# A change to a kernel

A Trainium2 kernel in raw Bass. Each change is traced through the code before it is run; then its result is given, and at the end why.

## The inputs

From the reference program:

~~~python
D_MODEL = 1024
BATCH = 1
SEQ = 256
DEPTH = 2
DEC_BATCH = 1
DEC_SEQ = 32
PAST_LEN = 256
CHUNK = 64
BLOCK = 16
GLA_HEADS = 4
GLA_DK = 48
GLA_DV = 96
GLA_GATE_RANK = 16
GLA_TAU = 16.0
HG_HEADS = 4
HG_DK = 64
HG_DV = 96
RG_WIDTH = 256
RG_BLOCKS = 4
RG_BLOCK_DIM = RG_WIDTH // RG_BLOCKS
RG_CONV = 4
RG_C = 8.0
MIX_WIDTH = GLA_HEADS * GLA_DV + HG_HEADS * HG_DV + RG_WIDTH
MEM_LEN = 256
XA_HEADS = 4
XA_DH = D_MODEL // XA_HEADS
D_FF = 2816
N_EXPERTS = 8
TOP_K = 2
N_DENSE = (DEPTH + 1) // 2
N_MOE = DEPTH // 2
EPS = 1e-6
IN_SIZES = (GLA_HEADS * GLA_DK, GLA_HEADS * GLA_DK, GLA_HEADS * GLA_DV, GLA_HEADS * GLA_DV, GLA_GATE_RANK,
            HG_HEADS * HG_DK, HG_HEADS * HG_DK, HG_HEADS * HG_DV, HG_HEADS * HG_DV,
            RG_WIDTH, RG_WIDTH)
IN_WIDTH = sum(IN_SIZES)
kernel_name = 'hymba_gla_hgrn2_rglru_stream_step'
~~~

The reference program's inputs, by name, type and shape:

~~~text
x_prompt: float32 [1, 256, 1024]
x_sample: float32 [1, 32, 1024]
state_gla: float32 [2, 1, 4, 48, 96]
state_hgrn: float32 [2, 1, 4, 64, 96]
state_rglru: float32 [2, 1, 256]
state_conv: float32 [2, 1, 3, 256]
cache_mem_k: float32 [2, 1, 256, 4, 256]
cache_mem_v: float32 [2, 1, 256, 4, 256]
mem_prompt: float32 [1, 256, 1024]
norm_mix: float32 [2, 1024]
norm_xattn: float32 [2, 1024]
norm_ffn: float32 [2, 1024]
norm_mem: float32 [2, 1024]
norm_final: float32 [1024]
w_in: float32 [2, 1024, 2960]
gla_wa2: float32 [2, 16, 192]
gla_ba: float32 [2, 192]
gla_onorm: float32 [2, 384]
hg_lb: float32 [2, 256]
hg_onorm: float32 [2, 384]
rg_conv_w: float32 [2, 4, 256]
rg_conv_b: float32 [2, 256]
rg_wr: float32 [2, 4, 64, 64]
rg_br: float32 [2, 256]
rg_wi: float32 [2, 4, 64, 64]
rg_bi: float32 [2, 256]
rg_lambda: float32 [2, 256]
w_out: float32 [2, 1024, 1024]
xa_wq: float32 [2, 1024, 1024]
xa_wk: float32 [2, 1024, 1024]
xa_wv: float32 [2, 1024, 1024]
xa_wo: float32 [2, 1024, 1024]
ffd_w1: float32 [1, 1024, 2816]
ffd_w3: float32 [1, 1024, 2816]
ffd_w2: float32 [1, 2816, 1024]
moe_router: float32 [1, 1024, 8]
moe_w1: float32 [1, 8, 1024, 2816]
moe_w3: float32 [1, 8, 1024, 2816]
moe_w2: float32 [1, 8, 2816, 1024]
~~~

## The kernel

This version passes the check below. Parts that the changes do not touch are left out, as marked.

~~~python
from contextlib import ExitStack
import numpy as np
import concourse.bass as bass
from concourse import mybir
F32 = mybir.dt.float32
F32R = mybir.dt.float32r
I32 = mybir.dt.int32
U32 = mybir.dt.uint32
ALU = mybir.AluOpType
ACT = mybir.ActivationFunctionType
AX = mybir.AxisListType
P = 128
D = 1024
KD = D // P
TP, TS = 256, 32
T = TP + TS
TILES = [(0, 128), (128, 128), (256, 32)]
LAYERS = 2
DK_G, DK_H, DV = 48, 64, 96
HEADS = 8
# ... lines 21 to 24 left out
MEM = 256
DFF = 2816
FT = DFF // P
STEPS = FT // 2
NE = 8
EPS = 1e-6
CH = 32
# ... lines 32 to 37 left out
SLOT = 2048
RING = 11
DSLOTS = 3
UNITS_E = 3 * STEPS
SPLITS = 3
WIDE = DFF // 512
# ... lines 44 to 53 left out
def dense_units():
    units = []
# ... lines 56 to 104 left out
def layer_program(nc, x_prompt, x_sample, state_gla, state_hgrn, state_rglru, state_conv, cache_mem_k, cache_mem_v,
# ... lines 106 to 110 left out
    units = dense_units()
    at = {}
    rows_y = nc.dram_tensor("moe_rows", [2 * T + C, D], F32, kind="Internal").ap()
    with ExitStack() as ctx:
# ... lines 115 to 117 left out
        def over(name, shape, offset, dt=F32R):
            return nc.alloc_sbuf_tensor_at(name, shape, dt, offset=offset)
        def sem(name):
            return ctx.enter_context(nc.semaphore(name))
        def view(base, off, *dims):
            n = int(np.prod(dims))
            flat = base[:, off:off + n]
            if len(dims) == 1:
                return flat
            names = " ".join("abcd"[i] for i in range(len(dims)))
            return flat.rearrange(f"p ({names}) -> p {names}", **{"abcd"[i]: dims[i] for i in range(1, len(dims))})
        ring = sb("ring", [P, RING * SLOT])
# ... lines 130 to 135 left out
        low = sb("low", [P, 9792])
# ... lines 137 to 156 left out
        ps = ctx.enter_context(nc.psum_tensor("ps", [P, 8, 512], F32))
        UP = DSLOTS * SLOT
# ... lines 159 to 175 left out
        pt = view(ring, UP + 11008, 8, T)
        prob = view(ring, UP + 13312, 3, 4, MEM)
        xtok = view(ring, UP, 3, D)
        mtok = view(ring, UP + 6912, 2, D)
        msq = view(ring, UP + 8960, D)
        stage = view(ring, UP + 6144, P)
        stage2 = view(ring, UP + 6272, P)
        prod = view(ring, UP + 12672, 2, T)
        v_tok = view(low, 0, 3, HEADS * DV)
        o_t = view(low, 2304, HEADS, T)
        a_comp = view(low, 2304, 2, 3, 4, CH)
        kd_tok = view(low, 2304 + 768, 3, 512)
        gate = view(low, 4608, HEADS, T)
        la = view(low, 6912, 2, T)
# ... lines 190 to 222 left out
        hg_hi = over("hg_hi", [P, KD, C], at["low"] + 4 * 3072)
        hg_lo = over("hg_lo", [P, KD, C], at["low"] + 4 * 3840)
        a_hi = over("a_hi", [P, 4, C], at["low"] + 4 * 8256)
        a_lo = over("a_lo", [P, 4, C], at["low"] + 4 * 8640)
        h_hi = over("h_hi", [P, KD, T], at["low"])
        xa_lo = over("xa_lo", [P, KD, T], at["hT"])
        ffn_lo = over("ffn_lo", [P, KD, T], at["ring"] + 4 * (UP + 13312))
        ox_hi = over("ox_hi", [P, KD, T], at["low"] + 4 * 2304)
        ox_lo = over("ox_lo", [P, KD, T], at["hT"])
        ff_hi = over("ff_hi", [P, FT, T], at["ring"] + 4 * UP)
        ff_lo = over("ff_lo", [P, FT, T], at["ring"] + 4 * (UP + FT * T))
        dw_hi = [over("dw_hi0", [P, SLOT], at["low"] + 4 * 4608), over("dw_hi1", [P, SLOT], at["low"] + 4 * 7488)]
        mg_hi = over("mg_hi", [P, KD, MEM], at["low"] + 4 * 7488)
# ... lines 236 to 241 stand in the diff
        y_hi = over("y_hi", [P, D], at["low"] + 4 * 3072)
        y_lo = over("y_lo", [P, D], at["low"] + 4 * 4096)
        acc01 = over("acc01", [P, 2, D], at["sq"], F32)
        acc2 = over("acc2", [P, D], at["xT"], F32)
        gain = over("gain", [P, D], at["xT"] + 4 * D, F32)
        xg = over("xg", [P, KD, T], at["kp"], F32)
        acc = [acc01[:, 0, :], acc01[:, 1, :], acc2[0:TS, :]]
        c_mix, c_xa, c_ff, c_mem, c_fin = 0, 16, 32, 48, 64
        c_lb, c_cb, c_br, c_bi, c_lam, c_cw, c_h0, c_c0 = 72, 76, 80, 84, 88, 92, 108, 112
        v_kA, v_kB, v_fb, v_sp, v_br, v_bi, v_ms = 0, 4, 8, 12, 16, 20, 24
        unit_in = [sem(f"unit_in{i}") for i in range(DSLOTS)]
# ... lines 253 to 299 left out
        qdec_ready = sem("qdec_ready")
# ... lines 301 to 307 left out
        mix_ready = sem("mix_ready")
# ... lines 309 to 336 left out
        rs_step = sem("rs_step")
        rs_ready = sem("rs_ready")
        out_ready = sem("out_ready")
        selT_ready = sem("selT_ready")
        ring_free = sem("ring_free")
# ... lines 342 to 347 stand in the diff
        h1_silu = sem("h1_silu")
        ff_hi_done = sem("ff_hi_done")
        ff_split = sem("ff_split")
        w2_half = sem("w2_half")
        kv_stored = sem("kv_stored")
# ... lines 353 to 372 left out
        for key, l, a, b in units:
            if key == "in":
                tag, m = {RX: ("rx", 2), RGT: ("rgt", 2), HF: ("hf", 2), HQ: ("hq", 2)}.get(a, (None, 0))
# ... lines 376 to 378 left out
                elif tag is None:
                    tag, m = ("v", 3) if GV <= a < GR or HI <= a < HGT else ("gate", 2)
                unit_last.append(last_of(tag, m))
            elif key in ("wk", "wv"):
                unit_last.append(last_of("kv", 2))
# ... lines 384 to 391 left out
            else:
                unit_last.append(CHUNK_NO["dn", a])
        landed, total = [], [0] * DSLOTS
        for n, (key, l, a, b) in enumerate(units):
            total[n % DSLOTS] += 32 if key == "out" else 16
# ... lines 397 to 403 stand in the diff
        NORMED = {0: 0, 3: KD, 5: 2 * KD, 6: 3 * KD}
        def unit_used(eng, n):
            key, l, a, b = units[n]
            if key == "w2" and b == 0:
                eng.wait_ge(w2_half, a + 1)
# ... lines 409 to 417 stand in the diff
        unit_of = {what: u for u, what in enumerate(of_unit)}
        up_done = {(kind, b): unit_of[kind, b, 1 if b < WIDE else 0] for kind in range(2) for b in range(BLOCKS)}
        def moe_slot(u):
            return (u + DSLOTS) % RING
        def as_kind(base, off, kind, b):
            if kind == 2:
# ... lines 424 to 426 left out
        def _(sp):
# ... lines 428 to 430 left out
            mats = {"in": w_in, "wk": xa_wk, "wv": xa_wv, "wq": xa_wq, "wo": xa_wo, "w1": ffd_w1, "w3": ffd_w3}
            qk_of = {("in", l, HF): l for l in range(LAYERS)}
            for n, (key, l, a, b) in enumerate(units):
                if n == 2:
                    sp.dma_start(mtok[:, :, :], mem_prompt[0].rearrange("(t p) d -> p t d", p=P)).then_inc(mem_in, 16)
                if (key, l, a) in qk_of:
# ... lines 437 to 440 left out
                    for i, off in enumerate((GQ, GK)):
# ... lines 442 to 445 left out
                if n >= DSLOTS:
                    unit_used(sp, n - DSLOTS)
                arrived = unit_in[n % DSLOTS]
                if key == "out":
                    sp.dma_start(slot(n, 10, P)[0:DV, 0:8, :],
                                 w_out[l][0:HEADS * DV, a:b].rearrange("(k p) n -> p k n", p=DV)).then_inc(arrived, 16)
                    sp.dma_start(slot(n, 10, P)[:, 8:10, :],
                                 w_out[l][HEADS * DV:, a:b].rearrange(by_feature, p=P)).then_inc(arrived, 16)
                elif key == "w2":
                    sp.dma_start(slot(n, STEPS, P),
                                 ffd_w2[0][STEPS * P * b:STEPS * P * (b + 1), P * a:P * a + P].rearrange(
                                     by_feature, p=P)).then_inc(arrived, 16)
                else:
                    sp.dma_start(slot(n, KD, b - a),
                                 mats[key][l][:, a:b].rearrange(by_feature, p=P)).then_inc(arrived, 16)
            def load(it, e, u, first=False):
                kind, s, half = of_unit[u]
                if u >= RING or not first:
                    sp.wait_ge(lo_done, it * UNITS_E + u - RING + 1)
                elif moe_slot(u) < DSLOTS:
# ... lines 466 to 468 left out
                dst = as_kind(ring, moe_slot(u) * SLOT, kind, s)
                if kind == 2:
                    src = moe_w2[0, bass.ds(e, 1), 256 * s:256 * s + 256, :].rearrange(
                        "e (k p) n -> p (e k) n", p=P)
                else:
                    w = moe_w3 if kind else moe_w1
                    rows_ = slice(512 * half, 512 * half + 512) if s < WIDE else slice(0, D)
                    src = w[0, bass.ds(e, 1), rows_, 512 * s:min(512 * s + 512, DFF)].rearrange(
# ... lines 477 to 497 left out
        def _(pool):
# ... lines 499 to 532 left out
            for l in range(LAYERS):
# ... lines 534 to 552 left out
                pool.wait_ge(act_emptied, emptied("kv", 16 * l + 7))
                pool.dma_start(mem_k_p[l, 0].rearrange("(t p) h d -> p t (h d)", p=P), kp[:, :, :]).then_inc(kv_stored, 16)
                def store_values():
                    pool.wait_ge(act_emptied, emptied("kv", 16 * l + 15))
# ... lines 557 to 604 left out
        def _(pe):
            state = {"c": 0, "u": 0, "m": 0}
            def mm(out, lhsT, rhs, first, last):
                return nc.tensor.matmul(out, lhsT, rhs, start=first, stop=last)
# ... lines 609 to 619 left out
            def next_unit(*dims):
                n = state["u"]
                state["u"] += 1
                pe.wait_ge(unit_in[n % DSLOTS], landed[n])
                return slot(n, *dims)
# ... lines 625 to 631 left out
            def next_split_unit(*dims):
                n, m = state["u"], state["m"]
                assert SPLIT_UNITS[m] == n
                state["u"] += 1
                state["m"] += 1
                pe.wait_ge(dw_split, m + 1)
                return view(hi_place(n, m), 0, *dims), view(dw_lo, (n % DSLOTS) * SLOT, *dims)
            def split_mm(out, xh, xl, wh, wl, first, last):
                mm(out, xh, wh, first, False)
                mm(out, xh, wl, False, False)
                return mm(out, xl, wh, False, last)
            def project_split(tag, w, m0, act_hi, act_lo, wait_tile=None):
                b = open_bank(tag)
                for k in range(KD):
                    if wait_tile is not None:
# ... lines 647 to 696 left out
            def kv_unit(j0, n):
                for j in range(j0, j0 + n):
                    if j % 2 == 0:
                        state["kvw"] = next_split_unit(KD, 256)
                    wh, wl = state["kvw"]
# ... lines 702 to 712 left out
            def turn_h(n):
                t_, g_ = TURNED[n]
                t0_, rows_ = TILES[t_]
# ... lines 716 to 721 left out
            for l in range(LAYERS):
# ... lines 723 to 792 left out
                for t, (t0, rows) in enumerate(TILES):
# ... lines 794 to 801 left out
                for c in range(NCH):
# ... lines 803 to 805 left out
                    for h in range(HEADS):
                        p0, pr = 64 * (h % 2), h // 2
                        last = mm(ps[p0:p0 + 64, 4 + c % 4, DV * pr:DV * pr + DV],
                                  kd_tok[r0:r0 + CH, tile, P * pr + p0:P * pr + p0 + 64],
                                  v_tok[r0:r0 + CH, tile, DV * h:DV * h + DV], True, True)
# ... lines 811 to 816 left out
                pe.wait_ge(qdec_ready, l + 1)
                for g in range(2):
# ... lines 819 to 821 left out
                    for h in range(4 * g, 4 * g + 4):
                        for t, (t0, rows) in enumerate(TILES):
                            mm(ps[0:DV, 4 + h % 4, t0:t0 + rows], v_tok[0:rows, t, DV * h:DV * h + DV],
                               a_full[0:rows, t, h // 2, h % 2, 0:rows], t == 0, False)
                    for c in range(NCH):
                        for h in range(4 * g, 4 * g + 4):
                            p0, pr = 64 * (h % 2), h // 2
                            s = s_all[p0:p0 + 64, c, pr, :] if c < 8 else s_init[p0:p0 + 64, pr, :]
                            last = mm(ps[0:DV, 4 + h % 4, CH * c:CH * c + CH], s, ql_t[p0:p0 + 64, pr, CH * c:CH * c + CH],
                                      False, c == NCH - 1)
                            if c == NCH - 1:
                                last.then_inc(o_ready, 1)
                for h in range(HEADS):
                    if h == 4:
                        kv_unit(13, 1)
                    pe.wait_ge(osq_ready, 8 * l + h + 1)
                    b = open_bank("oss")
# ... lines 839 to 852 stand in the diff
                        pe.wait_ge(cache_in, 32 * (l + 1))
                    for t in range(2):
                        for q4 in range(2):
                            b_ = open_bank("kt")
                            for j_ in range(4):
                                d_ = 4 * q4 + j_
# ... lines 859 to 861 left out
                for i in range(4):
                    w = next_split_unit(KD, 256)
                    for j in range(2):
                        project_split("wq", w, P * j, h_hi, xa_lo, norm_tile(3 * l + 1) if i == j == 0 else None)
# ... lines 866 to 870 left out
                def scores(t):
                    t0, rows = TILES[t]
                    keys = kts if t == 2 else ktp
                    for h in range(4):
# ... lines 875 to 879 left out
                        for j in range(2):
                            last = mm(ps[0:rows, bank, MEM * (h % 2):MEM * (h % 2) + MEM], qx[:, 2 * h + j, t0:t0 + rows],
# ... lines 882 to 900 left out
                for d in range(KD):
# ... lines 902 to 905 left out
                    for m in range(2):
                        mm(ps[:, b, 0:TP], vp[:, m, P * d:P * d + P], pt[:, 2 * h + m, 0:TP], m == 0, m == 1)
                    for m in range(2):
                        last = mm(ps[:, b, TP:T], vs[:, m, P * d:P * d + P], pt[:, 2 * h + m, TP:T], m == 0, m == 1)
# ... lines 910 to 923 left out
                if l == 0:
# ... lines 925 to 933 left out
                    for d in range(KD):
                        b = open_bank("dn")
                        for half in range(2):
                            wh, wl = next_split_unit(STEPS, P)
# ... lines 938 to 1000 left out
            def expert(it, last_one):
                def parts(kind, s, half=0):
# ... lines 1003 to 1006 left out
                def up(kind, b, half=0):
                    if kind == half == 0 and b:
                        pe.wait_ge(silu_ready, it * BLOCKS + b)
                    wh, wl = parts(kind, b, half)
# ... lines 1011 to 1024 left out
                def down(s):
# ... lines 1026 to 1028 left out
                    wh, wl = parts(2, s)
# ... lines 1030 to 1066 left out
                down(STEPS - 3)
                turn(WIDE)
                down(STEPS - 2)
                down(STEPS - 1)
# ... lines 1071 to 1074 left out
            for half in range(2):
                pe.wait_ge(y_hi_done, half + 1)
                for t, (t0, rows) in enumerate(TILES):
                    mm(ps[0:rows, (0, 4, 6)[t] + half, :], selT[0:C, t0:t0 + rows], y_hi[0:C, 512 * half:512 * half + 512],
                       True, False)
            for t, (t0, rows) in enumerate(TILES):
                for half in range(2):
                    pe.wait_ge(y_lo_done, half + 1)
                    last = mm(ps[0:rows, (0, 4, 6)[t] + half, :], selT[0:C, t0:t0 + rows],
# ... lines 1084 to 1086 left out
        def _(act):
# ... lines 1088 to 1099 left out
                return c % 4
            def f(out, in_, func, **kw):
                return nc.scalar.activation(out, in_, func, **kw)
            def unit_hi(count=1):
                for _ in range(count):
                    m = st["m"]
# ... lines 1106 to 1114 stand in the diff
                    unit_hi(before.get(d, 0))
                    wait_tile(d)
                    if i in SPLIT_NORM:
                        f(h_hi[:, d, :], xT[:, d, :], ACT.Copy, scale=par[:, gains + d:gains + d + 1]
                          ).then_inc(h_hi_done, 1)
                    f(sq[:, d, :], xT[:, d, :], ACT.Square).then_inc(squares_ready, 1)
                unit_hi(before.get(KD, 0))
                act.wait_ge(ssq_ready, i + 1)
                link(f(rstd[:, :], ps[:, 7, 0:T], ACT.Ln, scale=1.0 / D, bias=epsc[:, 0:1]))
                f(rstd[:, :], rstd[:, :], ACT.Exp, scale=-0.5).then_inc(rstd_ready, 1)
            def added(tag, n0):
                return lambda d: act.wait_ge(dve_emptied, emptied(tag, n0 + d))
# ... lines 1127 to 1144 left out
            act.dma_start(stage2[0:8, 0:DV], gla_onorm.rearrange("l (h v) -> (l h) v", v=DV)).then_inc(params_in, 16)
            act.dma_start(stage2[8:16, 0:DV], hg_onorm.rearrange("l (h v) -> (l h) v", v=DV)).then_inc(params_in, 16)
# ... lines 1147 to 1150 left out
            for l in range(LAYERS):
                norm(3 * l, added("dn", 0) if l else lambda d: act.wait_ge(resid_done, 1),
# ... lines 1153 to 1157 left out
                for j in range(2):
                    b = take("rx")
                    if l:
                        act.wait_ge(qdec_ready, l)
                    f(xc[:, j, 3:3 + TP], ps[:, b, 0:TP], ACT.Copy)
                    f(xc[:, j, 6 + TP:6 + TP + TS], ps[:, b, TP:T], ACT.Copy).then_inc(act_emptied, 1)
# ... lines 1164 to 1166 left out
                for j in range(2):
                    b = take("q")
                    f(q_t[:, j, :], ps[:, b, 0:T], ACT.Copy, scale=float(DK_G) ** -0.5).then_inc(act_emptied, 1)
                for j in range(2):
                    b = take("k")
                    f(k_t[:, j, :], ps[:, b, 0:T], ACT.Copy).then_inc(act_emptied, 1)
# ... lines 1173 to 1185 left out
                if l == 0:
                    for t in range(2):
                        for g in range(2):
                            b = take("mem")
                            f(memT[:, 4 * g:4 * g + 4, P * t:P * t + P],
                              ps[:, b, :].rearrange("p (j m) -> p j m", m=P), ACT.Copy).then_inc(act_emptied, 1)
# ... lines 1192 to 1198 left out
                f(gaT[0:RANK, :], ps[0:RANK, b, 0:T], ACT.Copy).then_inc(act_emptied, 1)
                def gate_copy(h):
                    b_ = take("gate")
                    f(gate[0:DV, h, :], ps[0:DV, b_, 0:T], ACT.Copy).then_inc(act_emptied, 1)
# ... lines 1203 to 1208 left out
                f(tn[:, :, :], la[:, :, :], ACT.Tanh, scale=-1.0).then_inc(tn_ready, 1)
                def value_copy(n):
                    for t, (t0, rows) in enumerate(TILES):
                        b_ = take("v")
                        f(v_tok[0:rows, t, 192 * n:192 * n + 192], ps[0:rows, b_, 0:192], ACT.Copy).then_inc(act_emptied, 1)
                def kv_copy(j0, n):
                    for j in range(j0, j0 + n):
                        b_ = take("kv")
                        dst = kp if j < 8 else vp
                        o = 256 * (j % 8 // 2)
                        f(dst[:, j % 2, o:o + 256], ps[:, b_, 0:256], ACT.Copy).then_inc(act_emptied, 1)
                        if j % 2 and j < 12:
                            unit_hi()
# ... lines 1222 to 1232 left out
                f(la[:, :, :], la[:, :, :], ACT.Exp).then_inc(beta_ready, 1)
# ... lines 1234 to 1252 left out
                f(mg_hi[:, :, :], memg[:, :, :], ACT.Copy).then_inc(mg_hi_done, 1)
                gate_copy(6)
                unit_hi()
# ... lines 1256 to 1258 left out
                unit_hi()
# ... lines 1260 to 1268 left out
                kv_copy(0, 5)
                for t, (t0, rows) in enumerate(TILES):
                    b = take("kdt")
                    f(kd_tok[0:rows, t, :], ps[0:rows, b, :], ACT.Copy).then_inc(act_emptied, 1)
                kv_copy(5, 5)
                act.wait_ge(lvl_taken, 6 * (l + 1))
                act.wait_ge(work_zeroed, l + 1)
                for blk in range(4):
                    r0 = CH * blk
                    nt = 3 if blk == 0 else 2
                    for pr in range(2):
                        for t in range(nt):
                            ins = f(a_full[r0:r0 + CH, t, :, pr, r0:r0 + CH], a_comp[r0:r0 + CH, pr, t, :, :], ACT.Copy)
                ins.then_inc(a_ready, 1)
# ... lines 1283 to 1297 stand in the diff
                    b = take("oss")
# ... lines 1299 to 1306 stand in the diff
                    act.wait_ge(mx_ready, 6 * l + 2 * t + g + 1)
                    for h in (2 * g, 2 * g + 1):
                        bank = (6 if t == 1 else 4) + h // 2
                        ins_ = f(prob[0:rows, t, h, :], ps[0:rows, bank, MEM * (h % 2):MEM * (h % 2) + MEM], ACT.Exp,
                                 scale=1.0 / 16, bias=att[0:rows, t, 4 + h:5 + h],
                                 accum_out=att[0:rows, t, 8 + h:9 + h])
                    ins_.then_inc(ex_ready, 1)
                def turn_copy(t):
                    t0, rows = TILES[t]
                    for g in range(2):
                        b_ = take("pt")
                        f(pt[:, 4 * g:4 * g + 4, t0:t0 + rows],
                          ps[:, b_, :].rearrange("p (j m) -> p j m", m=P)[:, :, 0:rows], ACT.Copy).then_inc(act_emptied, 1)
# ... lines 1320 to 1324 left out
                for d in range(KD):
                    c = CHUNK_NO["ox", 8 * l + d]
                    act.wait_ge(chunk_ready, c + 1)
                    f(ox_hi[:, d, :], ps[:, c % 4, 0:T], ACT.Copy).then_inc(h_hi_done, 1)
                if l == 0:
                    norm(2, added("wo", 0), {2: 1, 4: 1, 6: 1, 8: 1}, c_ff)
                if l == 0:
                    for step in range(STEPS):
# ... lines 1333 to 1335 left out
                        unit_hi(2)
                        for i in (2 * step, 2 * step + 1):
                            act.wait_ge(dve_emptied, emptied("h3", i))
                            f(ff_hi[:, i, :], prod[:, i % 2, :], ACT.Copy).then_inc(ff_hi_done, 1)
            def htok_copy(n):
# ... lines 1341 to 1345 left out
                f(htok[0:rows, t, 512 * g:512 * g + 512], ps[0:rows, b_, :], ACT.Copy).then_inc(act_emptied, 1)
            nc.scalar.preload_act_table_set("natural_log_exp_and_others")
            act.wait_ge(kv_stored, 16 * 2 * LAYERS)
            for d in range(KD):
                unit_hi(1 if d in (2, 4) else 0)
# ... lines 1351 to 1355 left out
                f(xg[:, d, :], xT[:, d, :], ACT.Copy, scale=par[:, gains:gains + 1]).then_inc(xg_ready, 1)
# ... lines 1357 to 1365 left out
            f(rs_tok[:, 0:2], ps[:, 4, 0:2], ACT.Copy).then_inc(rs_copied, 1)
            f(rs_tok[0:TS, 2:3], ps[0:TS, 4, 2:3], ACT.Copy).then_inc(rs_copied, 1)
            act.wait_ge(rs_copied, 2)
            act.wait_ge(act_emptied, emptied("htok", 5))
            for t, (t0, rows) in enumerate(TILES):
                f(htok[0:rows, t, :], htok[0:rows, t, :], ACT.Copy, scale=rs_tok[0:rows, t:t + 1]).then_inc(htok_ready, 1)
            def gather_hi(n):
                act.wait_ge(gathered, n)
                f(hg_hi[:, 0:5, :], ps[:, 5, 0:5 * C].rearrange("p (j m) -> p j m", m=C), ACT.Copy)
                f(hg_hi[:, 5:8, :], ps[:, 7, 0:3 * C].rearrange("p (j m) -> p j m", m=C), ACT.Copy).then_inc(hg_hi_done, 1)
            def weight_hi(it, u):
                act.wait_ge(moe_in[moe_slot(u)], it * (16 * UNITS_E // RING) + 16 * (u // RING + 1))
                act.wait_ge(w_used, it * UNITS_E + u + 1)
                f(view(w_hi, (u % SPLITS) * SLOT, SLOT), view(ring, moe_slot(u) * SLOT, SLOT),
                  ACT.Copy).then_inc(hi_done, 1)
            def expert(it, last_one):
# ... lines 1382 to 1387 left out
                def act_hi(b):
                    n = 4 if b < WIDE else 2
                    act.wait_ge(a_turned, it * BLOCKS + b + 1)
                    f(a_hi[:, 0:n, :], ps[:, 4, 0:n * C].rearrange("p (j m) -> p j m", m=C),
                      ACT.Copy).then_inc(a_hi_done, 1)
                for u in range(SPLITS, UNITS_E):
# ... lines 1394 to 1398 left out
                    if u == 5 and last_one:
                        act.wait_ge(sel_turned, 1)
                        f(selT[0:C, :], ps[0:C, 6, 0:T], ACT.Copy).then_inc(selT_ready, 1)
# ... lines 1402 to 1410 left out
            def x_copy(t):
                rows = TILES[t][1]
                for g in range(2):
# ... lines 1414 to 1416 left out
                    f(acc[t][:, 512 * g:512 * g + 512], ps[0:rows, b_, :], ACT.Copy).then_inc(act_emptied, 1)
# ... lines 1418 to 1433 left out
            for half in range(2):
                f(y_hi[0:C, 512 * half:512 * half + 512], ps[0:C, 2 + half, :], ACT.Copy).then_inc(y_hi_done, 1)
            for t, (t0, rows) in enumerate(TILES):
# ... lines 1437 to 1444 left out
        def _(dve):
# ... lines 1446 to 1457 left out
                st["c"] += 1
                return c % 4
            def unit_lo(count=1):
                for _ in range(count):
                    m = st["m"]
# ... lines 1463 to 1470 stand in the diff
                    dve.wait_ge(h_hi_done, H_BASE[i] + k + 1)
                    V.scalar_tensor_tensor(out=low_tile[:, k, :], in0=xT[:, k, :], scalar=par[:, gains + k:gains + k + 1],
                                           in1=h_hi[:, k, :].bitcast(F32), op0=ALU.mult, op1=ALU.subtract
                                           ).then_inc(h_split, 1)
                for d in range(KD):
                    unit_lo(before.get(d, 0))
                    b_ = take(tag)
                    if scaled:
                        link(V.tensor_tensor(prod[:, d % 2, :], ps[:, b_, 0:T], rstd[:, :], ALU.mult))
                        V.tensor_tensor(xT[:, d, :], xT[:, d, :], prod[:, d % 2, :], ALU.add).then_inc(dve_emptied, 1)
                    else:
                        V.tensor_tensor(xT[:, d, :], xT[:, d, :], ps[:, b_, 0:T], ALU.add).then_inc(dve_emptied, 1)
                    if split and d:
                        low_part(d - 1)
                if split:
                    low_part(KD - 1)
                unit_lo(before.get(KD, 0))
            def norm(i, gains):
                dve.wait_ge(rstd_ready, i + 1)
                for k in range(KD):
                    V.scalar_tensor_tensor(out=hT[:, k, :], in0=xT[:, k, :], scalar=par[:, gains + k:gains + k + 1],
                                           in1=rstd[:, :], op0=ALU.mult, op1=ALU.mult).then_inc(normed, 1)
# ... lines 1493 to 1495 left out
            for t, (t0, rows) in enumerate(TILES):
# ... lines 1497 to 1508 left out
            for l in range(LAYERS):
                norm(3 * l, c_mix + 8 * l)
                if l == 0:
# ... lines 1512 to 1514 left out
                    link(V.tensor_tensor(drv[:, 32:34], lb[:, 0:2], drv[:, 40:42], ALU.subtract))
                    link(V.tensor_tensor(drv[:, 34:36], lb[:, 2:4], drv[:, 40:42], ALU.subtract))
# ... lines 1517 to 1528 left out
                    for i, h in enumerate(LEVELS):
# ... lines 1530 to 1616 left out
                def level_e(i):
# ... lines 1618 to 1622 left out
                    V.tensor_tensor(ev[:, :, h:2 * h], bv[:, :, h:2 * h], mid, ALU.subtract).then_inc(e_ready, 1)
                def level_qk(i):
# ... lines 1625 to 1630 left out
                    ins_ = V.tensor_tensor(blocks(ql_t, 2 * h)[:, :, h:2 * h], blocks(q_t, 2 * h)[:, :, h:2 * h],
                                           ev[:, :, h:2 * h], ALU.mult)
                    ins_.then_inc(lvl_qk, 1)
                    dve.wait_ge(lvl_qk, 5 * l + i + 1)
                def level_take(idx):
                    dve.wait_ge(lvl_ready, 6 * l + idx + 1)
                    b0 = 4 if idx % 2 else 6
                    for pr in range(2):
# ... lines 1639 to 1641 left out
                        ins_ = V.copy_predicated(a_comp[0:CH, pr, 2, :, :],
                                                 masks[0:CH, idx:idx + 1, :].to_broadcast([CH, 4, CH]),
                                                 ps[0:CH, b0 + pr, 8 * CH:12 * CH].rearrange("p (g c) -> p g c", c=CH))
                    ins_.then_inc(lvl_taken, 1)
# ... lines 1646 to 1649 left out
                link(V.tensor_tensor(u_t[:, :, :], la[:, :, :], la[:, :, :], ALU.mult))
# ... lines 1651 to 1658 left out
                for j in range(2):
                    V.tensor_tensor_scan(out=tn[:, j, 0:TP], data0=la[:, j, 0:TP], data1=it_[:, j, 0:TP], initial=0.0,
                                         op0=ALU.mult, op1=ALU.add)
                    h0 = c_h0 + 2 * l + j
                    ins = V.tensor_tensor_scan(out=tn[:, j, TP:T], data0=la[:, j, TP:T], data1=it_[:, j, TP:T],
                                               initial=par[:, h0:h0 + 1], op0=ALU.mult, op1=ALU.add)
                link(ins)
                for g, t_ in enumerate((TP - 1, T - 1)):
                    V.tensor_copy(small[:, 4 * g + 2 * l:4 * g + 2 * l + 2], tn[:, :, t_])
                link(V.tensor_tensor(la[:, :, :], tn[:, :, :], gb[:, :, :], ALU.mult))
                level_take(1)
                for i in range(1, 5):
# ... lines 1671 to 1673 left out
                    else:
                        bv, ev = blocks(b_t, CH), blocks(e_t, CH)
                        V.tensor_tensor(ev[:, :, :], bv[:, :, CH - 1:CH].to_broadcast([P, PAIRS * NCH, CH]), bv[:, :, :],
                                        ALU.subtract).then_inc(e_ready, 1)
                        unit_lo(2)
                    if i == 3:
                        dve.wait_ge(mg_hi_done, l + 1)
                        V.tensor_tensor(mg_lo[:, :, :], memg[:, :, :], mg_hi[:, :, :].bitcast(F32),
                                        ALU.subtract).then_inc(mg_split, 1)
# ... lines 1683 to 1686 left out
                V.tensor_tensor(ql_t[:, :, :], q_t[:, :, :], e_t[:, :, :], ALU.mult).then_inc(qdec_ready, 1)
                unit_lo(2)
# ... lines 1689 to 1693 left out
                for c in range(NCH):
                    s_in = s_all[:, c, :, :] if c < 8 else s_init[:, :, :]
                    s_out = s_all[:, c + 1, :, :] if c < 7 else s_fin[:, c - 7, :, :]
                    link(V.tensor_tensor(s_out, s_in, eb[:, :, c, CH - 1:CH].to_broadcast([P, PAIRS, DV]), ALU.mult))
                    dve.wait_ge(kv_ready, 9 * l + c + 1)
                    V.tensor_tensor(s_out, s_out, ps[:, 4 + c % 4, 0:PAIRS * DV].rearrange("p (a v) -> p a v", v=DV),
                                    ALU.add).then_inc(kv_taken, 1)
                    dve.wait_ge(kv_taken, 9 * l + c + 1)
# ... lines 1702 to 1707 stand in the diff
                    col = 4 * l + h if h < 4 else 8 + 4 * l + h - 4
                    dve.wait_ge(o_taken, 8 * l + h + 1)
# ... lines 1710 to 1720 stand in the diff
                        for q4 in range(2):
                            b_ = take("kt")
                            V.tensor_copy((kts if g else ktp)[:, 4 * q4:4 * q4 + 4, P * t:P * t + P],
                                          ps[:, b_, :].rearrange("p (j m) -> p j m", m=P)).then_inc(dve_emptied, 1)
                for j in range(8):
# ... lines 1726 to 1729 left out
                    if j in (1, 3, 5):
                        unit_lo()
# ... lines 1732 to 1740 left out
                def divide(t, g):
# ... lines 1742 to 1744 left out
                    for h in (2 * g, 2 * g + 1):
                        ins_ = V.tensor_scalar(prob[0:rows, t, h, :], prob[0:rows, t, h, :],
                                               att[0:rows, t, 12 + h:13 + h], None, ALU.mult)
                    ins_.then_inc(pr_ready, 1)
# ... lines 1749 to 1760 left out
                unit_lo()
                for d in range(KD):
                    b = take("ox")
                    dve.wait_ge(h_hi_done, KD * (3 * l + 1) + d + 1)
                    V.tensor_tensor(ox_lo[:, d, :], ps[:, b, 0:T], ox_hi[:, d, :].bitcast(F32), ALU.subtract
                                    ).then_inc(dve_emptied, 1)
                if l:
                    add_residual("wo", {2: 1, 4: 1})
                else:
                    add_residual("wo", {2: 1, 4: 1, 6: 1, 8: 1}, (2, c_ff, ffn_lo))
                    dve.wait_ge(rstd_ready, 3)
                if l == 0:
                    for step in range(STEPS):
# ... lines 1774 to 1776 left out
                        unit_lo()
# ... lines 1778 to 1785 left out
                        for i in (2 * step, 2 * step + 1):
                            dve.wait_ge(ff_hi_done, i + 1)
                            V.tensor_tensor(ff_lo[:, i, :], prod[:, i % 2, :], ff_hi[:, i, :].bitcast(F32),
                                            ALU.subtract).then_inc(ff_split, 1)
# ... lines 1790 to 1841 left out
            def gather_lo(n):
# ... lines 1843 to 1845 left out
                V.tensor_tensor(hg_lo[:, 5:8, :], ps[:, 7, 0:3 * C].rearrange("p (j m) -> p j m", m=C),
                                hg_hi[:, 5:8, :].bitcast(F32), ALU.subtract).then_inc(hg_ready, 1)
# ... lines 1848 to 1850 left out
            def weight_lo(it, u):
                dve.wait_ge(hi_done, it * UNITS_E + u + 1)
                off = (u % SPLITS) * SLOT
                V.tensor_tensor(view(w_lo, off, SLOT), view(ring, moe_slot(u) * SLOT, SLOT),
                                view(w_hi, off, SLOT).bitcast(F32), ALU.subtract).then_inc(lo_done, 1)
            def expert(it, last_one):
# ... lines 1857 to 1863 left out
                def act_lo(b):
                    n = 4 if b < WIDE else 2
                    dve.wait_ge(a_hi_done, it * BLOCKS + b + 1)
                    V.tensor_tensor(a_lo[:, 0:n, :], ps[:, 4, 0:n * C].rearrange("p (j m) -> p j m", m=C),
                                    a_hi[:, 0:n, :].bitcast(F32), ALU.subtract).then_inc(a_split, 1)
# ... lines 1869 to 1926 left out
            for half in range(2):
                dve.wait_ge(y_hi_done, half + 1)
                V.tensor_tensor(y_lo[0:C, 512 * half:512 * half + 512], ps[0:C, 2 + half, :],
                                y_hi[0:C, 512 * half:512 * half + 512].bitcast(F32), ALU.subtract).then_inc(y_lo_done, 1)
# ... lines 1931 to 1964 left out
~~~

## The check

Each version is built for the chip and then run in the instruction-level simulator with its race detector on. The run must end, and the outputs must be finite and agree with the reference within bounds. A version can fail by a data race, a semaphore race, a deadlock, NaN or inf, wrong values, a read of memory that it has not written, or a refusal by the build. The simulator fills memory that was never written with NaN and refuses most reads of bytes that still belong to an earlier tile.

## Change 1, to the kernel above

~~~diff
--- before.py
+++ after.py
@@ -236,6 +236,11 @@
         mg_lo = over("mg_lo", [P, KD, MEM], at["ring"] + 4 * (UP + 13056))
         kvw_hi = [over("kvw_hi0", [P, SLOT], at["sq"]), over("kvw_hi1", [P, SLOT], at["hT"])]
         dw_lo = over("dw_lo", [P, DSLOTS * SLOT], at["ring"])
+        out_hi = [over("out_hi0", [P, 10 * P], at["ring"] + 4 * UP), over("out_hi1", [P, 10 * P], at["ring"] + 4 * (UP + 10 * P))]
+        la_hi = over("la_hi", [P, 2, T], at["ring"] + 4 * (UP + 20 * P))
+        la_lo = over("la_lo", [P, 2, T], at["low"] + 4 * 6912)
+        o_hi = over("o_hi", [P, HEADS, T], at["ring"] + 4 * (UP + 3456))
+        o_lo = over("o_lo", [P, HEADS, T], at["low"] + 4 * 2304)
         w_hi = over("w_hi", [P, SPLITS * SLOT], at["hT"])
         w_lo = over("w_lo", [P, SPLITS * SLOT], at["hT"] + 4 * SPLITS * SLOT)
         selT = over("selT", [P, T], at["low"] + 4 * 7256)
@@ -342,6 +347,10 @@
         dw_hi_done = sem("dw_hi_done")
         dw_split = sem("dw_split")
         h_hi_done = sem("h_hi_done")
+        la_hi_done = sem("la_hi_done")
+        la_split = sem("la_split")
+        o_hi_done = sem("o_hi_done")
+        o_split = sem("o_split")
         mg_hi_done = sem("mg_hi_done")
         mg_split = sem("mg_split")
         h_split = sem("h_split")
@@ -397,7 +406,11 @@
             landed.append(total[n % DSLOTS])
         DENSE_LAST = CHUNK_NO["wo", 8 * LAYERS - 1] + 1
         ATT_LAST = CHUNK_NO["ox", 8 * LAYERS - 1] + 1
-        SPLIT_UNITS = [n for n, unit in enumerate(units) if unit[0] != "in" and unit[0] != "out"]
+        SPLIT_UNITS = [n for n, unit in enumerate(units) if unit[0] != "in"]
+        KINDS = [{"wk": "kv", "wv": "kv", "out": "out"}.get(units[n][0], "dw") for n in SPLIT_UNITS]
+        NTH = [KINDS[:m].count(kind) for m, kind in enumerate(KINDS)]
+        PLACE_BEFORE = [next((p for p in range(m) if KINDS[p] == kind and NTH[p] == NTH[m] - 2), None)
+                        for m, kind in enumerate(KINDS)]
         H_BASE = {1: 0, 2: 2 * KD, 4: 3 * KD}
         SPLIT_NORM = {1: 0, 2: KD, 4: 2 * KD}
         POOLED = [1, 2, 3, 4, 5]
@@ -409,9 +422,9 @@
             else:
                 eng.wait_ge(chunk_ready, unit_last[n] + 1)
         def hi_place(n, m):
-            return (kvw_hi if units[n][0] in ("wk", "wv") else dw_hi)[m % 2]
+            return {"kv": kvw_hi, "out": out_hi, "dw": dw_hi}[KINDS[m]][NTH[m] % 2]
         def unit_words(n):
-            return STEPS * P if units[n][0] == "w2" else SLOT
+            return {"w2": STEPS * P, "out": 10 * P}.get(units[n][0], SLOT)
         def slot(n, *dims):
             return view(ring, (n % DSLOTS) * SLOT, *dims)
         of_unit = expert_units()
@@ -839,14 +852,18 @@
                     close_bank(mm(ps[0:DV, b, 0:T], ones[0:DV, 0:DV], osq[0:DV, h, :], True, True))
                 kv_unit(14, 2)
                 for d in range(KD):
-                    w = next_unit(10, P)
+                    wh, wl = next_split_unit(10, P)
                     b = open_bank("out")
+                    if d == 0:
+                        pe.wait_ge(la_split, l + 1)
+                    for j in range(2):
+                        split_mm(ps[:, b, 0:T], wh[:, 8 + j, :], wl[:, 8 + j, :], la_hi[:, j, :], la_lo[:, j, :],
+                                 j == 0, False)
                     for h in range(HEADS):
                         if d == 0:
-                            pe.wait_ge(mix_ready, HEADS * l + h + 1)
-                        mm(ps[:, b, 0:T], w[0:DV, h, :], o_t[0:DV, h, :], h == 0, False)
-                    for j in range(2):
-                        last = mm(ps[:, b, 0:T], w[:, 8 + j, :], la[:, j, :], False, j == 1)
+                            pe.wait_ge(o_split, HEADS * l + h + 1)
+                        last = split_mm(ps[:, b, 0:T], wh[0:DV, h, :], wl[0:DV, h, :], o_hi[0:DV, h, :], o_lo[0:DV, h, :],
+                                        False, h == HEADS - 1)
                     close_bank(last)
                 def turn_keys(g):
                     if g:
@@ -1106,9 +1123,13 @@
                     n = SPLIT_UNITS[m]
                     st["m"] += 1
                     act.wait_ge(unit_in[n % DSLOTS], landed[n])
-                    if m >= 2:
-                        unit_used(act, SPLIT_UNITS[m - 2])
-                    f(view(hi_place(n, m), 0, unit_words(n)), slot(n, unit_words(n)), ACT.Copy).then_inc(dw_hi_done, 1)
+                    if PLACE_BEFORE[m] is not None:
+                        unit_used(act, SPLIT_UNITS[PLACE_BEFORE[m]])
+                    if units[n][0] == "out":
+                        f(view(hi_place(n, m), 0, 8 * P)[0:DV, :], slot(n, 8 * P)[0:DV, :], ACT.Copy)
+                        f(hi_place(n, m)[:, 8 * P:10 * P], slot(n, 10 * P)[:, 8 * P:10 * P], ACT.Copy).then_inc(dw_hi_done, 1)
+                    else:
+                        f(view(hi_place(n, m), 0, unit_words(n)), slot(n, unit_words(n)), ACT.Copy).then_inc(dw_hi_done, 1)
             def norm(i, wait_tile, before={}, gains=None):
                 nc.scalar.preload_act_table_set("natural_log_exp_and_others")
                 for d in range(KD):
@@ -1283,15 +1304,21 @@
                 f(gate[0:DV, :, :], gate[0:DV, :, :], ACT.Silu).then_inc(gate_silu, 1)
                 kv_copy(10, 2)
                 nc.scalar.preload_act_table_set("natural_log_exp_and_others")
+                act.wait_ge(qdec_ready, l + 1)
+                f(la_hi[:, :, :], la[:, :, :], ACT.Copy).then_inc(la_hi_done, 1)
                 for h in range(HEADS):
                     if h == 4:
                         kv_copy(12, 1)
+                        unit_hi()
                     act.wait_ge(o_ready, 8 * l + h + 1)
                     if h == 0:
                         act.wait_ge(a_ready, l + 1)
                         act.wait_ge(qdec_ready, l + 1)
                     f(osq[0:DV, h, :], ps[0:DV, 4 + h % 4, 0:T], ACT.Square).then_inc(osq_ready, 1)
                     f(o_t[0:DV, h, :], ps[0:DV, 4 + h % 4, 0:T], ACT.Copy).then_inc(o_taken, 1)
+                def head_hi(h):
+                    act.wait_ge(mix_ready, HEADS * l + h + 1)
+                    f(o_hi[0:DV, h, :], o_t[0:DV, h, :], ACT.Copy).then_inc(o_hi_done, 1)
                 for h in range(HEADS):
                     if h == 4:
                         kv_copy(13, 1)
@@ -1299,8 +1326,14 @@
                     f(osq[0:DV, h, :], ps[0:DV, b, 0:T], ACT.Ln, scale=1.0 / DV, bias=epsc[0:DV, 0:1]).then_inc(act_emptied, 1)
                     act.wait_ge(act_emptied, emptied("oss", 8 * l + h))
                     f(osq[0:DV, h, :], osq[0:DV, h, :], ACT.Exp, scale=-0.5).then_inc(ors_ready, 1)
-                kv_copy(14, 2)
-                norm(3 * l + 1, added("out", 8 * l), {6: 1, 8: 1}, c_xa + 8 * l)
+                    if h > 1:
+                        head_hi(h - 2)
+                head_hi(HEADS - 2)
+                head_hi(HEADS - 1)
+                kv_copy(14, 1)
+                unit_hi()
+                kv_copy(15, 1)
+                norm(3 * l + 1, added("out", 8 * l), {d: 1 for d in range(1, KD + 1)}, c_xa + 8 * l)
                 unit_hi(4)
                 def exps(t, g):
                     rows = TILES[t][1]
@@ -1463,8 +1496,11 @@
                     n = SPLIT_UNITS[m]
                     st["m"] += 1
                     dve.wait_ge(dw_hi_done, m + 1)
-                    V.tensor_tensor(view(dw_lo, (n % DSLOTS) * SLOT, unit_words(n)), slot(n, unit_words(n)),
-                                    view(hi_place(n, m), 0, unit_words(n)).bitcast(F32), ALU.subtract).then_inc(dw_split, 1)
+                    parts = [(DV, 0, 8 * P), (P, 8 * P, 10 * P)] if units[n][0] == "out" else [(P, 0, unit_words(n))]
+                    for rows_, c0, c1 in parts:
+                        ins_ = V.tensor_tensor(view(dw_lo, (n % DSLOTS) * SLOT, c1)[0:rows_, c0:c1], slot(n, c1)[0:rows_, c0:c1],
+                                               hi_place(n, m)[0:rows_, c0:c1].bitcast(F32), ALU.subtract)
+                    ins_.then_inc(dw_split, 1)
             def add_residual(tag, before={}, split=None, scaled=False):
                 def low_part(k):
                     i, gains, low_tile = split
@@ -1702,6 +1738,8 @@
                     if c in (4, 6):
                         unit_lo()
                 unit_lo(2)
+                dve.wait_ge(la_hi_done, l + 1)
+                V.tensor_tensor(la_lo[:, :, :], la[:, :, :], la_hi[:, :, :].bitcast(F32), ALU.subtract).then_inc(la_split, 1)
                 dve.wait_ge(gate_silu, l + 1)
                 done = st["s"]
                 for h in range(HEADS):
@@ -1710,11 +1748,21 @@
                     V.scalar_tensor_tensor(out=o_t[0:DV, h, :], in0=o_t[0:DV, h, :], scalar=par2[0:DV, col:col + 1],
                                            in1=gate[0:DV, h, :], op0=ALU.mult, op1=ALU.mult).then_inc(dve_step, 1)
                     st["s"] += 1
+                def head_lo(h):
+                    dve.wait_ge(o_hi_done, HEADS * l + h + 1)
+                    V.tensor_tensor(o_lo[0:DV, h, :], o_t[0:DV, h, :], o_hi[0:DV, h, :].bitcast(F32), ALU.subtract
+                                    ).then_inc(o_split, 1)
+                unit_lo()
                 for h in range(HEADS):
                     dve.wait_ge(dve_step, done + h + 1)
                     dve.wait_ge(ors_ready, 8 * l + h + 1)
                     V.tensor_tensor(o_t[0:DV, h, :], o_t[0:DV, h, :], osq[0:DV, h, :], ALU.mult).then_inc(mix_ready, 1)
-                add_residual("out", {6: 1, 8: 1}, (3 * l + 1, c_xa + 8 * l, xa_lo))
+                    if h > 2:
+                        head_lo(h - 3)
+                for h in range(HEADS - 3, HEADS):
+                    head_lo(h)
+                unit_lo()
+                add_residual("out", {d: 1 for d in range(1, KD + 1)}, (3 * l + 1, c_xa + 8 * l, xa_lo))
                 dve.wait_ge(rstd_ready, 3 * l + 2)
                 def key_copies(g):
                     for t in range(2):
~~~

### Trace

1. The hunks, in order.
- Hunk 1: new aliases `out_hi` (ring words UP+0..2560), `la_hi` (UP+2560..3136), `o_hi` (UP+3456..5760), `la_lo` (over `la`, low 6912), `o_lo` (over `o_t`, low 2304).
- Hunk 2: semaphores `la_hi_done`, `la_split`, `o_hi_done`, `o_split`.
- Hunk 3: "out" units join `SPLIT_UNITS`; new `KINDS`, `NTH`, `PLACE_BEFORE`.
- Hunk 4: `hi_place` picks by kind and `NTH % 2`; `unit_words` is 1280 for "out".
- Hunk 5: PE's out projection uses split matmuls, `la` first, heads after; waits on `la_split`, `o_split` replace `mix_ready`.
- Hunk 6: ACT `unit_hi` waits on `PLACE_BEFORE[m]` and copies "out" units in two parts.
- Hunk 7: ACT writes `la_hi` after `qdec_ready`; one `unit_hi()` at h == 4; `head_hi`.
- Hunk 8: ACT `head_hi` calls, one `unit_hi()` between `kv_copy(14, 1)` and `kv_copy(15, 1)`, `norm` schedule {1..8}.
- Hunks 9 to 11: DVE `unit_lo` in two parts, `la_lo`, `head_lo`, two `unit_lo()`, `add_residual` schedule {1..8}.

2. Do the split counts agree? Old ACT: {6: 1, 8: 1} gives 2 per layer here. New: 1 + 1 + 8 = 10, the difference being the 8 "out" units. DVE: 1 + 1 + 8 = 10 against 2, the same. PE takes 8 more through `next_split_unit(10, P)`. In ACT `kv_copy` calls `unit_hi` for odd j below 12; with the three printed `unit_hi()` calls and those at j = 1..11, the count before the new call cannot be fully formed, because lines are left out. The old code reached wq0 at norm d = 6, so all kv units were split by then; the first new call is therefore out0, the second out1, norm d = 1..6 give out2..out7, and d = 7, 8 give wq0, wq1. The sequence is consistent.

3. Does the unit chain deadlock? SP loads unit n after `unit_used(sp, n - DSLOTS)`. With the last three kv units as A, B, C: out0 needs A used, out1 needs B used (`last_of("kv", 2)`, chunks j = 12, 13), out2 needs C used (j = 14, 15).
- ACT's first `unit_hi()` follows `kv_copy(12, 1)`, so chunk 11 is closed and out0 can land.
- The second follows `kv_copy(14, 1)`, so chunk 13 is closed.
- out2 at norm d = 1: PE ran `kv_unit(14, 2)` before the out loop. `PLACE_BEFORE` is out0, met when PE closes out chunk 0, which needs `dw_split` for out0, `la_split` and eight `o_split`, all issued earlier on DVE.
- out7 at d = 6 waits for out chunk 5, which needs out5's low part at DVE d = 4, which needs ACT d = 4. No cycle.
- wq0 at d = 7 needs out5 used; fine. wq1 at d = 8 needs out6 used; its low part comes at DVE d = 5.

4. DVE against ACT in the head loop. DVE's new `unit_lo()` waits for out0's high part, issued by ACT at h == 4 of the first loop, before `o_taken` for heads 4..7, which DVE has already passed. ACT `head_hi(0)` at h = 2 waits `mix_ready` ≥ 8l+1, which needs `ors_ready` 8l+1, issued at h = 0. DVE `head_lo(0)` at h = 3 needs `o_hi_done` 8l+1, issued at ACT h = 2. Last trips: ACT `head_hi(7)` waits `mix_ready` 8l+8, which DVE gives at h = 7 before `head_lo(4)`. Each semaphore has one incrementing engine and 8 increments per layer. DVE's second `unit_lo()` waits out1's high part after `kv_copy(14, 1)`; PE chunk 14 needs nothing later from DVE. These waits are all met.

5. DVE's `la_hi_done` wait. ACT reaches the copy after `kv_copy(10, 2)`, whose `unit_hi` at j = 11 is already awaited by DVE's earlier `unit_lo(2)`. `qdec_ready` l+1 comes from DVE before the state loop. No cycle through these lines.

6. Is `la` final when ACT reads it? DVE writes it last in `link(V.tensor_tensor(la, tn, gb, ALU.mult))`, before `ql_t ... .then_inc(qdec_ready, 1)`. The body of `link` is left out; its use before dependent reads, such as `s_out`, marks it as the same-engine wait. ACT waits `qdec_ready` l+1, so the write is ordered before the copy. DVE's in-place `la_lo` waits `la_hi_done`, so ACT's read is finished. PE waits `la_split` at d == 0, covering `la_hi` and `la_lo` both.

7. `o_hi`, `o_lo`. ACT reads `o_t[0:DV, h]` after `mix_ready`; DVE reads `o_t` and overwrites it as `o_lo` after `o_hi_done`, which chains through ACT back to its own `mix_ready` write. PE reads rows 0:96 after `o_split` 8l+h+1. `h_hi` covers low 0..2304 and `dw_hi0` starts at 4608, so neither touches 2304..4608. The removed `mix_ready` wait on PE is implied by `o_split`.

8. Two-part copies with one increment. The Trainium skill, "PSUM — Partial Sum Buffer", states that the ScalarE and VectorE queues are strict FIFO and that an increment attached to an instruction fires on its completion; it does not state in so many words that the first copy has landed by then. The parts write disjoint columns (0:1024 and 1024:1280) and read only landed bytes: rows 0:96 of blocks 0..7, all rows of blocks 8, 9, matching the two DMAs and `landed` of 32. The first, unsignalled part is issued ahead of the signalled one on an in-order queue, so the exposure is small. No unwritten rows 96:128 are read by ACT, DVE or PE.

9. Do the new ring regions collide? They span UP+0..5760, below `stage` at 6144. The views on lines 159 to 175 are left out, so which tensors live there during the mixer is not printed. Timing from printed lines: `la_hi` is written after `qdec_ready`; `out_hi0` at h == 4, after `o_ready` for heads 0..3, while PE still reads `a_full`, `s_all`, `ql_t` for heads 4..7; `o_hi` while `osq` is live. Among the printed occupants of that span are `xtok` (input stage) and `ff_hi` (layer 0 feed-forward), both finished before these writes through the norm chain, and `ff_hi` is rewritten only after the out projection. `out_hi` reuse across layers is covered by `PLACE_BEFORE` (NTH 8 waits NTH 6).

10. `dw_hi` reuse. wq0 now waits on the previous "dw" unit of the same parity rather than m−2, which may be none in layer 0. `dw_hi0` overlays `gate` (4608..6656), last read by DVE before `o_split`; wq0 is copied after `added("out")` for d = 6, later than before by one trip. `dw_hi1` at 7488 overlays `mg_hi`, whose PE readers precede out chunk 6 in matmul order. Closed.

11. Accumulation and operands. Old order started on h == 0; new `start` is on `wh[:, 8]` with j == 0, full 128 partitions by 288 columns, the rest add, `stop` on h = 7. The call `split_mm(out, wh, wl, hi, lo)` puts weights as `lhsT`: wh·hi + wh·lo + wl·hi, shapes [K,128] by [K,288]. All operands are float32r SBUF tensors starting at partition 0; DVE inputs share quadrant 0. No new SBUF is allocated; four semaphores are added.

12. Weighing. Counts agree, no wait cycle appears, and every printed producer is ordered before its reader. The riskiest new access is ACT's write to `out_hi0` at h == 4 into ring space whose other occupants are not printed; among printed lines, the in-place `o_lo` write is closed by `dve.wait_ge(o_hi_done, HEADS * l + h + 1)`. A data race on that ring span remains possible but is not shown. The forecast is a pass.

Verdict before the run: it passes the check (chance of passing: 62 in 100).

### Result

The version passed the check. It also gave the right result on a Trainium2 chip.

## Why change 1 passed

A near version read memory that it had not written, or went out of bounds:

~~~text
RuntimeError: Attempt to read data for sbuf tensor ring (id: 6) accessed memory that's potentially conflicting with
  - dw_lo_66 (line 119, 
~~~

From that version to this one:

~~~diff
--- before.py
+++ after.py
@@ -1126,5 +1126,9 @@
                     if PLACE_BEFORE[m] is not None:
                         unit_used(act, SPLIT_UNITS[PLACE_BEFORE[m]])
-                    f(view(hi_place(n, m), 0, unit_words(n)), slot(n, unit_words(n)), ACT.Copy).then_inc(dw_hi_done, 1)
+                    if units[n][0] == "out":
+                        f(view(hi_place(n, m), 0, 8 * P)[0:DV, :], slot(n, 8 * P)[0:DV, :], ACT.Copy)
+                        f(hi_place(n, m)[:, 8 * P:10 * P], slot(n, 10 * P)[:, 8 * P:10 * P], ACT.Copy).then_inc(dw_hi_done, 1)
+                    else:
+                        f(view(hi_place(n, m), 0, unit_words(n)), slot(n, unit_words(n)), ACT.Copy).then_inc(dw_hi_done, 1)
             def norm(i, wait_tile, before={}, gains=None):
                 nc.scalar.preload_act_table_set("natural_log_exp_and_others")
@@ -1493,6 +1497,9 @@
                     st["m"] += 1
                     dve.wait_ge(dw_hi_done, m + 1)
-                    V.tensor_tensor(view(dw_lo, (n % DSLOTS) * SLOT, unit_words(n)), slot(n, unit_words(n)),
-                                    view(hi_place(n, m), 0, unit_words(n)).bitcast(F32), ALU.subtract).then_inc(dw_split, 1)
+                    parts = [(DV, 0, 8 * P), (P, 8 * P, 10 * P)] if units[n][0] == "out" else [(P, 0, unit_words(n))]
+                    for rows_, c0, c1 in parts:
+                        ins_ = V.tensor_tensor(view(dw_lo, (n % DSLOTS) * SLOT, c1)[0:rows_, c0:c1], slot(n, c1)[0:rows_, c0:c1],
+                                               hi_place(n, m)[0:rows_, c0:c1].bitcast(F32), ALU.subtract)
+                    ins_.then_inc(dw_split, 1)
             def add_residual(tag, before={}, split=None, scaled=False):
                 def low_part(k):
~~~

The weak place is the split of an "out" weight unit. Its first DMA fills only `slot(n, 10, P)[0:DV, 0:8, :]`, rows 0:96 of columns 0:1024; the second fills all rows of columns 1024:1280. `dw_lo` lies over `at["ring"]`, and `unit_lo` wrote the low part of the unit three places earlier into the same slot. Rows 96:128 of columns 0:1024 therefore still belong to `dw_lo`.

The near version read the whole `slot(n, unit_words(n))` under the name `ring`, and the message names that pair: `ring` against `dw_lo_66`. It names no instruction; the ScalarE copy in `unit_hi` is likely, since the subtract waits on `dw_hi_done`. The deciding rule is the check's, confirmed by the message: most reads of bytes still owned by an earlier tile are refused.

Two lines keep this version right: `slot(n, 8 * P)[0:DV, :]` on ScalarE and `parts = [(DV, 0, 8 * P), (P, 8 * P, 10 * P)]` on VectorE. Each reads only bytes that the two DMAs landed. The whole-slot read remains for other units, whose single DMA is split with `p=P` and covers all 128 rows.

Of columns 0:1024 TensorE takes only `wh[0:DV, h, :]` and `wl[0:DV, h, :]`, so the stale rows would likely not reach an output on a chip (not run).

The trace in hindsight. Step 8 decided it by matching both reads to the two DMAs, though it did not name `dw_lo` as owner of rows 96:128, and step 12 ranked `out_hi0` as riskier.

Step 2 is false in "the three printed `unit_hi()` calls": two standalone calls are printed before `kv_copy(0, 5)`. With six at odd j from 1 to 11 they make 8, the number of kv units (16 chunks, two each).

Steps 6 (`link`), 9 (ring views) and 10 (readers of `mg_hi`) rested on left-out lines. The pass with the race detector settles, for the check, step 9's ring overlap and step 8's single increment.

To carry over. When a change adds a whole-slot copy or subtract for a new kind of unit in raw Bass, compare the rows and columns read with those its DMAs fill, and find which alias last wrote the remainder of the slot.
